# A change to a kernel

A Trainium2 kernel in raw Bass. Each change is traced through the code before it is run; then its result is given, and at the end why.

## The inputs

From the reference program:

~~~python
D_MODEL = 1024
BATCH = 1
SEQ = 256
DEPTH = 2
N_MIXERS = 3
HEAD_DIM = 64
DIFF_HEADS = D_MODEL // (2 * HEAD_DIM)
ATTN_QBLOCK = 128
DIL_HEADS = D_MODEL // HEAD_DIM
DIL_PATTERNS = ((128, 1), (512, 4), (2048, 16))
DIL_QBLOCK = 64
RWKV_HEADS = D_MODEL // HEAD_DIM
DECAY_LORA = 64
AAA_LORA = 64
GATE_LORA = 128
MEM_LEN = 256
XATT_HEADS = 4
D_FF = 2816
CONV_WIDTH = 3
ALPHA = (2 * DEPTH) ** 0.25
BETA = (8 * DEPTH) ** -0.25
LN_EPS = 1e-5
GN_EPS = 64e-5
NEG_INF = -1e30
N_A = len(range(0, DEPTH, N_MIXERS))
N_B = len(range(1, DEPTH, N_MIXERS))
N_C = len(range(2, DEPTH, N_MIXERS))
GRID_W = 64
CTX_LEN = 256
N_MIXERS_2 = 2
EPS = 1e-6
SSD_EXPAND = 2
D_INNER = SSD_EXPAND * D_MODEL
SSD_HEADDIM = 64
SSD_HEADS = D_INNER // SSD_HEADDIM
SSD_GROUPS = 8
SSD_HPG = SSD_HEADS // SSD_GROUPS
SSD_STATE = 128
SSD_CONV_K = 5
SSD_CHUNK = 64
SSD_GN = SSD_GROUPS * SSD_STATE
SSD_CONV_DIM = D_INNER + 2 * SSD_GN
SSD_PROJ_DIM = D_INNER + SSD_CONV_DIM + 2 * SSD_HEADS
def setup_inputs(seed=0):
    out = dict(first_inputs(seed))
    for name, value in second_inputs(seed + 1).items():
        if name != "x":
            out[name + "_2"] = value
    return out
def setup_inputs(seed=0):
    import zlib
    import numpy as np
    out = dict(_drawn_inputs(seed))
    spreads = {}
    factors = {'diff_lambda': 5.956, 'ssd_d_skip_2': 8.0}
    for name, (base, spread) in spreads.items():
        noise = np.random.default_rng([zlib.crc32(name.encode()), seed]).standard_normal(out[name].shape)
        drawn = base * np.exp(spread * noise) if base else spread * noise
        out[name] = jnp.asarray(drawn.astype(out[name].dtype))
    for name, factor in factors.items():
        out[name] = (out[name] * factor).astype(out[name].dtype)
    return out
~~~

## The kernel

This version passes the check below. Parts that the changes do not touch are left out, as marked.

~~~python
import math
from contextlib import ExitStack, contextmanager
import concourse.bass as bass
import numpy as np
from concourse import mybir
F32 = mybir.dt.float32
F32R = mybir.dt.float32r
I32 = mybir.dt.int32
ALU = mybir.AluOpType
ACT = mybir.ActivationFunctionType
AX = mybir.AxisListType
P = 128
D = 1024
T = 256
NT = T // P
KC = D // P
# ... lines 17 to 125 left out
def build(nc, slabs, x_in, xT_in, memT_in, ctx_in, pt_in, row_in, ln_in, wdt_in, out):
    with ExitStack() as ctx:
# ... lines 128 to 133 left out
        S = {name: ctx.enter_context(nc.semaphore(name)) for name in SEMS}
# ... lines 135 to 163 left out
        arena = sb("arena", [P, 28672])
# ... lines 165 to 223 left out
        xn = [cut(at, NT, D) for at in (8192, 12288, 4096, 12288)]
# ... lines 225 to 291 left out
        gate_row, bias_row = lnrow[:, 0, :], lnrow[:, 1, :]
# ... lines 293 to 325 left out
            pool.wait_ge(S["x_ready"], L.took("x_ready", 2 * NT))
            bias_load(12)
            pool.memset(tri[:, :, :, :], 1.0).then_inc(S["g_step"], 1)
            pool.wait_ge(S["g_step"], L.own("g_step"))
            for m, (op, sign) in enumerate([(ALU.is_ge, 1), (ALU.is_ge, -1),
                                            (ALU.is_gt, 1), (ALU.is_gt, -1)]):
                pool.affine_select(out=tri[:, m, :, :], in_=tri[:, m, :, :], compare_op=op,
                                   fill=0.0, base=0, pattern=[[-sign * P, NT], [sign, T]],
                                   channel_multiplier=-sign).then_inc(S["consts"], 1)
                pool.wait_ge(S["consts"], L.own("consts"))
            for c in range(4, 32):
                lo_half(c)
            for j in range(6):
                lo_swo(j)
            rstd(second=True)
            lo_swo(6)
            lo_swo(7)
            lo("h0", 0)
            lo("h0", 1)
            rstd()
            rstd()
            los("h0", 2, 1)
            for j in range(11):
                lo("ho0", j)
            lo("pw1", 0)
            lo("pw1", 1)
            rstd()
            rstd()
            for j in range(2, KC):
                lo("pw1", j)
            rstd()
            rstd()
            lo("h1", 0)
            lo("h1", 1)
            rstd()
            pool.wait_ge(S["row_used"], L.took("row_used"))
            bias_load(13)
            rstd()
            los("h1", 2, 1)
            for j in range(11):
                lo("ho1", j)
            for tt in range(NT):
                rstd()
                pool.wait_ge(S["out_ready"], L.took("out_ready"))
                pool.dma_start(out[:, tt, :], x[:, tt, :]).then_inc(S["stored"], 16)
            pool.wait_ge(S["stored"], 16 * NT)
        def more_vector(v, L, step, network, split_x, by_chunks, norm_stats, norm_scale):
            def rms_tile(tt, dst):
                v.wait_ge(S["sq_ready"], L.took("sq_ready", 2))
                v.scalar_tensor_tensor(out=st_var, in0=sq4[:, 2 * tt:2 * tt + 1].to_broadcast([P, 2]),
                                       scalar=EPS, in1=sq4[:, 2 * tt + 1:2 * tt + 2].to_broadcast([P, 2]),
                                       op0=ALU.add, op1=ALU.add).then_inc(S["var_ready"], 1)
                v.wait_ge(S["var_ready"], L.own("var_ready"))
                v.wait_ge(S["rstd_ready"], L.took("rstd_ready"))
                if dst is None:
                    return
                v.tensor_scalar(dst[:, tt, :], x[:, tt, :], st_rstd[:, 0:1], None, ALU.mult) \
                    .then_inc(S["n_ready"], 1)
                v.wait_ge(S["n_ready"], L.own("n_ready"))
            def gains(layer, part, name):
                g = pt[:, PT[name]].unsqueeze(2).to_broadcast([P, KC, 2])
                v.scalar_tensor_tensor(out=modA_v, in0=mod[:, layer, part, :, :], scalar=1.0,
# ... lines 388 to 394 stand in the diff
                for tt in range(NT):
                    for h in range(2):
                        b = 2 * tt + h
                        c = slice(h * 512, (h + 1) * 512)
                        v.wait_ge(full["dve"][b], L.filled(b))
                        t = dist[:, h, :]
                        if bias:
                            v.tensor_tensor(t, bank[b][:, :], bias_row[:, c], ALU.add) \
                                .then_inc(free["dve"][b], 1)
                            v.wait_ge(free["dve"][b], L.freed(b))
                            ins = v.tensor_tensor(t, t, gate_row[:, c], ALU.mult)
                            if b == 3:
                                ins.then_inc(S["row_used"], 1)
                                v.wait_ge(S["row_used"], L.own("row_used"))
                            else:
                                step(ins)
                        elif by_row is not None:
                            v.scalar_tensor_tensor(out=t, in0=bank[b][:, :],
                                                   scalar=by_row[:, tt:tt + 1], in1=gate_row[:, c],
                                                   op0=ALU.mult, op1=ALU.mult) \
                                .then_inc(free["dve"][b], 1)
                            v.wait_ge(free["dve"][b], L.freed(b))
                        else:
                            v.tensor_tensor(t, bank[b][:, :], gate_row[:, c], ALU.mult) \
                                .then_inc(free["dve"][b], 1)
                            v.wait_ge(free["dve"][b], L.freed(b))
                        v.tensor_tensor(x[:, tt, c], x[:, tt, c], t, ALU.add) \
                            .then_inc(S["res_ready"], 1)
                        v.wait_ge(S["res_ready"], L.own("res_ready"))
                    after(tt)
            def rms_var(acc2, width):
                v.tensor_scalar(var2, acc2, 1.0 / width, EPS, ALU.mult, ALU.add) \
                    .then_inc(S["var_ready"], 1)
                v.wait_ge(S["var_ready"], L.own("var_ready"))
            def rms_scale(dst, src, tt):
                v.tensor_scalar(dst[:, tt, :], src[:, tt, :], rstd2[:, tt:tt + 1], None, ALU.mult) \
                    .then_inc(S["n_ready"], 1)
                v.wait_ge(S["n_ready"], L.own("n_ready"))
            gains(0, 1, "nm0")
            v.wait_ge(S["sq_ready"], L.took("sq_ready", NT))
            rms_var(sq[:, 0, :], D)
            v.wait_ge(S["rstd_ready"], L.took("rstd_ready"))
            for tt in range(NT):
                rms_scale(ctxN, ctxN, tt)
            v.wait_ge(S["wdt_hi"], L.took("wdt_hi"))
            v.tensor_tensor(wdt2[:, :, 64:128], wdt, wdt2[:, :, 0:64].bitcast(F32), ALU.subtract) \
                .then_inc(S["wdt_ready"], 1)
            v.wait_ge(S["wdt_ready"], L.own("wdt_ready"))
            for q in range(4):
                v.wait_ge(free["act"][4 + q], marks["ctxT"][4 + q])
                ck = slice(2 * q, 2 * q + 2)
                step(v.tensor_copy(s_hi[:, 0, ck, :], sideT[:, ck, :]))
                v.tensor_tensor(s_lo[:, ck, 0:T], sideT[:, ck, :], s_hi[:, 0, ck, :].bitcast(F32),
                                ALU.subtract).then_inc(S["c_split"], 1)
                v.wait_ge(S["c_split"], L.own("c_split"))
            norm_stats(0, 5)
            norm_scale(0)
            norm_stats(1, 5)
            v.wait_ge(S["sq_ready"], L.took("sq_ready"))
            rms_var(sq[:, 1, 0:1].to_broadcast([P, NT]), D)
            norm_scale(1)
# ... lines 456 to 652 left out
            residual(0, lambda tt: rms_tile(tt, xn[0]), by_row=rstd2)
            network("h0")
            gains(1, 1, "nm1")
            residual(1, lambda tt: rms_tile(tt, xn[1]))
# ... lines 657 to 690 left out
                    step(v.bn_stats(st_bn[:, tt, h, :], vN2[:, tt, h * 512:(h + 1) * 512]))
                step(v.bn_aggr(st_mv[:, tt, :], st_bn[:, tt, :, :]))
                v.tensor_scalar(st_var, st_mv[:, tt, 1:2].to_broadcast([P, 2]), EPS, None,
                                ALU.add).then_inc(S["var_ready"], 1)
                v.wait_ge(S["var_ready"], L.own("var_ready"))
                v.wait_ge(S["rstd_ready"], L.took("rstd_ready"))
                v.tensor_scalar(vN2[:, tt, :], vN2[:, tt, :], st_mv[:, tt, 0:1],
                                st_rstd[:, 0:1], ALU.subtract, ALU.mult).then_inc(S["n_ready"], 1)
                v.wait_ge(S["n_ready"], L.own("n_ready"))
            gains(1, 4, "nf1")
            residual(2, lambda tt: rms_tile(tt, xn[2]), bias=True)
            network("h1")
            def to_out(tt):
                rms_tile(tt, None)
                if tt == 0:
                    v.wait_ge(S["in_ln"], 16 * 8)
                v.scalar_tensor_tensor(out=x[:, tt, :], in0=x[:, tt, :], scalar=st_rstd[:, 0:1],
                                       in1=bias_row, op0=ALU.mult, op1=ALU.mult) \
                    .then_inc(S["out_ready"], 1)
                v.wait_ge(S["out_ready"], L.own("out_ready"))
            residual(3, to_out)
        def context(a, L, copy_out, hi, at):
            if at == 3:
                a.wait_ge(S["in_ctx"], 16)
                a.wait_ge(S["hT_ready"], 2 * FC)
                for tt in range(NT):
                    a.activation(junk[1 + tt], ctxN[:, tt, :], ACT.Square, accum_out=sq[:, 0, tt:tt + 1]) \
                        .then_inc(S["sq_ready"], 1)
                a.wait_ge(S["in_wdt"], 16)
                a.activation(wdt2[:, :, 0:64], wdt, ACT.Copy).then_inc(S["wdt_hi"], 1)
            if at == 8:
                a.wait_ge(S["mod_ready"], L.took("mod_ready"))
                for q in range(4):
                    a.wait_ge(full["act"][4 + q], L.filled(4 + q))
                    for c in range(2):
                        k = 2 * q + c
                        ins = a.activation(sideT[:, k, :], bank[4 + q][:, c * T:(c + 1) * T],
                                           ACT.Identity, scale=modA_v[:, k, 0:1],
                                           bias=mod_col(0, 0, k, 0))
                        if c:
                            ins.then_inc(free["act"][4 + q], 1)
                            L.freed(4 + q)
                        else:
                            ins.then_inc(S["a_step"], 1)
        def more_scalar(a, L, copy_out, proj_T, proj_N, x_to_T, network, hi):
            def mod_out(dst, scale, bias, chunks=KC, func=ACT.Identity):
                for at in range(0, chunks, 8):
                    for q in range(4):
                        a.wait_ge(full["act"][4 + q], L.filled(4 + q))
                        for c in range(2):
                            k = at + 2 * q + c
                            ins = a.activation(dst[:, k, :], bank[4 + q][:, c * T:(c + 1) * T],
                                               func, scale=scale(k),
                                               **({"bias": bias(k)} if bias else {}))
                            if c:
                                ins.then_inc(free["act"][4 + q], 1)
                                L.freed(4 + q)
                            else:
                                ins.then_inc(S["a_step"], 1)
            def modulated(dst, layer, part, s):
                mod_out(dst, lambda k: modA_v[:, k, s:s + 1],
# ... lines 752 to 758 stand in the diff
                a.activation(half_of(c)[:, :, :], half_slab(ring, c), ACT.Copy) \
                    .then_inc(S["hi_ready"], 1)
            def hi_swo(j):
                g = FIRST["swo"] + j
                a.wait_ge(landed[g % RING], 16 * (g // RING + 1))
                for h in range(2):
                    c = slice(h * SLAB // 2, (h + 1) * SLAB // 2)
                    a.activation(w_swo[j % 4][:, c], ring[:, g % RING, c], ACT.Copy) \
                        .then_inc(S["hi_ready"], 1)
            def first_tap(dst, src, j):
                scw, scb = PT["scw"].start + 64 + j, PT["scb"].start + j
                return a.activation(dst, src, ACT.Identity, scale=pt[:, scw:scw + 1],
                                    bias=pt[:, scb:scb + 1])
            for c in range(4):
                hi_half(c)
            copy_out(4, dtT[:, 0:T], bank[4][:, 0:T])
            for tt in range(NT):
                a.wait_ge(S["x_ready"], marks["x_ready"] + 2 * (tt + 1))
                a.activation(junk[tt], x[:, tt, :], ACT.Square, accum_out=sq[:, 1, tt:tt + 1]) \
                    .then_inc(S["sq_ready"], 1)
            for j in range(4):
                copy_out(j, gate_row[:, j * T:(j + 1) * T], bank[j][:, T:2 * T])
            modulated(xlat, 0, 0, 1)
            a.activation(expA, row[:, ROW["a_log"]], ACT.Exp).then_inc(S["a_step"], 1)
            for j in range(24 + 2):
                if j == 1:
                    copy_out(7, dtT[:, T:2 * T], bank[7][:, 0:T])
                if j < 24:
                    a.wait_ge(full["act"][j % 4], L.filled(j % 4))
                    first_tap(cpre[:, j % 4, :], bank[j % 4][:, :], j).then_inc(S["pre0_ready"], 1)
                    hi_half(j + 4)
                if j == 3:
                    a.wait_ge(S["abs_ready"], L.took("abs_ready"))
                    a.activation(tmp[5], tmp[4], ACT.Exp, scale=-1.0).then_inc(S["e_ready"], 1)
                if j >= 2:
                    k = j - 2
                    b = 4 + k % 4
                    if k < 16:
                        copy_out(b, xsN[:, :, k * P:(k + 1) * P],
                                 bank[b][:, :].rearrange("p (n c) -> p n c", n=4))
                    else:
                        copy_out(b, bN[:, :, (k - 16) * P:(k - 15) * P],
                                 bank[b][:, 0:256].rearrange("p (n c) -> p n c", n=2))
                if j == 7:
                    a.wait_ge(S["cum_ready"], L.took("cum_ready"))
                    a.activation(eN, cumN, ACT.Exp).then_inc(S["ean_ready"], 1)
                if j < 24:
                    a.wait_ge(free["dve"][j % 4], marks["conv"][j % 4] + j // 4 + 1)
                    if j < 16:
                        a.activation(cact[:, j % 4, :], cpre[:, j % 4, :], ACT.Silu) \
                            .then_inc(S["cact_ready"], 1)
                    else:
                        a.activation(bT[:, j - 16, :], cpre[:, j % 4, T:2 * T], ACT.Silu) \
                            .then_inc(S["a_step"], 1)
                        a.activation(cact[:, j % 4, 0:T], cpre[:, j % 4, 0:T], ACT.Silu) \
                            .then_inc(S["cact_ready"], 1)
            for j in range(4):
                a.wait_ge(full["act"][j], L.filled(j))
                for c in range(2):
                    part = slice(c * T, (c + 1) * T)
                    first_tap(cpre[:, j, part], bank[j][:, part], 24 + 2 * j + c) \
                        .then_inc(S["pre0_ready" if c else "a_step"], 1)
                for c in (28 + 2 * j, 29 + 2 * j):
                    if c < 32:
                        hi_half(c)
                a.wait_ge(free["dve"][j], marks["conv"][j] + 7)
                a.activation(cT[:, 2 * j:2 * j + 2, :], cpre[:, j, :].rearrange(
                    "p (c t) -> p c t", c=2), ACT.Silu).then_inc(
                        S["conv_done" if j == 3 else "a_step"], 1)
            for g in range(SG):
                copy_out(4 + g % 4, h0T[:, g, :])
            def turned(g):
                a.wait_ge(S["yz_ready"], L.took("yz_ready"))
                for tt in range(NT):
                    ins = a.activation(junk_y[:, 2 * g + tt, :], ring_y[g % 2][:, tt, :],
                                       ACT.Square, accum_out=ssum[:, tt, g:g + 1])
                    ins.then_inc(S["sq_ready" if tt else "a_step"], 1)
                snw = PT["snw"].start + 2 * g
                a.wait_ge(full["act"][7], L.filled(7))
                for c in range(2):
                    a.activation(yT_hi[:, 2 * g + c, :], bank[7][:, c * T:(c + 1) * T], ACT.Copy,
                                 scale=pt[:, snw + c:snw + c + 1]) \
                        .then_inc(S["y_hi" if c else "a_step"], 1)
            for q in range(SH):
                g = q // 4
                a.wait_ge(free["dve"][q % 2], marks["heads2"][q % 2] + q // 2 + 1)
                a.activation(seg[:, q % 2, :], seg[:, q % 2, :], ACT.Exp) \
                    .then_inc(S["dec_ready"], 1)
                if q % 4 == 0:
                    a.wait_ge(full["act"][2], L.filled(2))
                    for n, (c0, c1, at) in enumerate([(0, 256, 0), (384, 512, 256), (0, 128, 384),
                                                      (256, 512, 512)]):
                        ins = a.activation(gT[:, g % 2, at:at + c1 - c0], bank[2][:, c0:c1],
                                           ACT.Copy)
                        if n == 3:
                            ins.then_inc(free["act"][2], 1)
                            L.freed(2)
                        else:
                            ins.then_inc(S["a_step"], 1)
                if q % 4 == 1:
                    a.wait_ge(full["act"][3], L.filled(3))
                    a.activation(ring_z[g % 2],
                                 bank[3][:, :].rearrange("p (t c) -> p t c", t=NT),
                                 ACT.Silu).then_inc(free["act"][3], 1)
                    L.freed(3)
                if q % 4 == 3 and g >= 1:
                    turned(g - 1)
                if q == SH - 2:
                    hi_swo(0)
            a.wait_ge(free["dve"][6], marks["inter"])
            for j in range(1, 4):
                hi_swo(j)
            turned(SG - 1)
            for j in range(4, 8):
                hi_swo(j)
            hi("h0", 0)
            hi("h0", 1)
            def row_squares(n):
                for tt in range(NT):
                    for h in range(2):
                        c = slice(h * 512, (h + 1) * 512)
                        a.wait_ge(S["res_ready"], L.took("res_ready"))
                        a.activation(xn[n][:, tt, c], x[:, tt, c], ACT.Square, scale=1.0 / 32,
# ... lines 882 to 890 stand in the diff
            def diagonals(j):
                for k in range(CONF_K):
                    w = pt[:, PT["dww"].start + k * KC + j:PT["dww"].start + k * KC + j + 1]
                    ins = a.activation(diag[j][:, k, :], ident[:, :], ACT.Copy, scale=w)
                    ins.then_inc(S["diag_ready" if k == CONF_K - 1 else "a_step"], 1)
# ... lines 896 to 904 stand in the diff
                    hi("pw1", j + 2)
                a.wait_ge(full["act"][j % 4], L.filled(j % 4))
                a.activation(uraw[:, j, 0:T], bank[j % 4][:, 0:T], ACT.Identity,
                             bias=pt[:, pb1 + j:pb1 + j + 1]).then_inc(S["a_step"], 1)
                a.activation(uraw[:, j, T:2 * T], bank[j % 4][:, T:2 * T], ACT.Sigmoid,
                             bias=pt[:, pb1 + 8 + j:pb1 + 9 + j]).then_inc(free["act"][j % 4], 1)
                L.freed(j % 4)
            diagonals(1)
            for j in range(PE_CONV):
                b = PT["dwb"].start + j
                copy_out(j, vT[:, j, :], bank[j][:, 0:T], bias=pt[:, b:b + 1])
            clg, clb = PT["clg"].start, PT["clb"].start
            for tt in range(NT):
                for q in range(2):
                    b = 4 + 2 * tt + q
                    copy_out(b, vN2[:, tt, q * 512:(q + 1) * 512])
            mod_out(wT, lambda k: pt[:, clg + k:clg + k + 1], lambda k: pt[:, clb + k:clb + k + 1],
                    func=ACT.Silu)
# ... lines 923 to 940 stand in the diff
                            for c in range(2):
                                k = at + 2 * q + c
                                ins = pe.transpose(
                                    bank[4 + q][:, c * T + tt * P:c * T + (tt + 1) * P],
# ... lines 945 to 957 stand in the diff
                    if c % 4 == 3:
                        fill(ins, b, "act")
                marks.setdefault("gate", []).append(mark("act"))
            def network(stage):
                for_rounds("act")
                marks[stage] = mark("act")
                pairs = split_pairs()
                with L.rounds(5, {("act", q): 1 for q in range(4)} | {("took", "lo_ready"): 8}):
                    for u in range(4):
                        col_T_split(stage, u, u, waits=pairs if u == 0 else None)
                for u in range(2):
                    col_T_split(stage, 20 + u, u)
            def half(c, dst, hi_, lo_, new, waits=None):
                if new:
                    pe.wait_ge(S["lo_ready"], L.took("lo_ready"))
                wh, wl = half_of(c), half_slab(w_lo, c)
                for k in range(KC):
                    if waits and k % 2 == 0:
                        pe.wait_ge(S[waits], L.took(waits))
                    ins = pe.matmul(dst, wh[:, k, :], hi_(k), start=(k == 0), stop=False)
                    begun(ins, k == 0 and c % 2 == 0 and waits != "c_split" and (c >= 4 or not new))
                    pe.matmul(dst, wh[:, k, :], lo_(k), start=False, stop=False)
                    ins = pe.matmul(dst, wl[:, k, :], hi_(k), start=False, stop=(k == KC - 1))
                return ins
            ctx = (lambda k: s_hi[:, 0, k, :], lambda k: s_lo[:, k, 0:T])
            lat = (lambda k: s_hi[:, 1, k, :], lambda k: s_lo[:, k, T:2 * T])
            both = (lambda k: s_hi[:, :, k, :],
                    lambda k: s_lo[:, k, :].rearrange("p (s t) -> p s t", s=2))
            def time_steps(b, src):
                pe.wait_ge(free_of(b), frees(b))
                for k in range(KC):
                    pe.matmul(bank[b][:, 0:T], wdt2[:, k, :], src[0](k), start=(k == 0), stop=False)
                    ins = pe.matmul(bank[b][:, 0:T], wdt2[:, k, :], src[1](k), start=False,
                                    stop=(k == KC - 1))
                fill(ins, b, "act")
            def turn(src, tt):
                if tt == 0:
                    for b_ in (4, 5, 6, 7):
                        pe.wait_ge(free_of(b_), frees(b_))
                pe.wait_ge(S["n_ready"], L.took("n_ready"))
                for q in range(4):
                    for c in range(2):
                        k = 2 * q + c
                        ins = pe.transpose(bank[4 + q][:, c * T + tt * P:c * T + (tt + 1) * P],
                                           src[:, tt, k * P:(k + 1) * P], ident[:, :])
                    if tt:
                        fill(ins, 4 + q, "act")
            pe.wait_ge(S["wdt_ready"], L.took("wdt_ready"))
            pe.wait_ge(S["c_split"], L.took("c_split", 4))
            time_steps(4, ctx)
            for c in range(4):
                pe.wait_ge(free_of(c), frees(c))
                half(c, bank[c][:, 0:T], *ctx, True)
                if c == 1:
                    turn(xn2, 0)
            for j in range(4):
                for c in (2 * j, 2 * j + 1):
                    ins = pe.matmul(bank[j][:, T + (c % 2) * P:T + (c % 2 + 1) * P],
                                    mod_col(0, 2, c, 1).to_broadcast([P, P]), ident[:, :],
                                    start=True, stop=True)
                fill(ins, j, "act")
            marks.setdefault("gate", []).append(mark("act"))
            turn(xn2, 1)
            marks["latT"] = mark("act")
            for b_ in (0, 1, 2, 3):
                pe.wait_ge(free_of(b_), frees(b_))
            marks["conv"] = mark("dve")
            for j in range(24 + 2):
# ... lines 1026 to 1041 left out
                if j == 6:
                    pe.wait_ge(S["dA_ready"], L.took("dA_ready"))
                    pe.wait_ge(S["consts"], L.took("consts", 4))
                    for b_ in (5, 6):
                        pe.wait_ge(free_of(b_), frees(b_))
# ... lines 1047 to 1089 left out
            for b_ in (0, 1, 2, 3, 4, 5, 6, 7):
                pe.wait_ge(free_of(b_), frees(b_))
# ... lines 1092 to 1118 left out
                        fill(ins, 2, "act")
                    if j == 1:
                        col_N("sz", g, 3, "act", xlat)
                    if j == 3 and g >= 1:
                        turn_y(g - 1)
                if q >= 2:
                    k = q - 2
                    h, p = k % 4, k % 2
                    pe.wait_ge(S["m_ready"], L.took("m_ready"))
                    if h == 0:
                        pe.wait_ge(free_of(4), frees(4))
                    m = mT[:, p, :]
                    for tt, parts in enumerate([[(0, 0, 0), (1, 0, 384), (1, 1, 512)],
                                                [(0, 0, 128), (0, 1, 256), (1, 1, 640)]]):
                        for n, (d, st, at) in enumerate(parts):
                            xa = st * 256 + h * 64
                            ins = pe.matmul(bank[4][:, tt * 256 + h * 64:tt * 256 + (h + 1) * 64],
                                            m[:, at:at + P], xdt[:, (k // 4) % 2, d, xa:xa + 64],
                                            start=(n == 0), stop=(n == 2))
                    if h == 3:
                        fill(ins, 4, "dve")
                    elif k == SH - 3:
                        ins.then_inc(S["m_used"], 1)
                    if h == 0:
                        for d in range(2):
                            pe.wait_ge(free_of(5 + d), frees(5 + d))
                            for tt in range(NT):
                                ins = pe.matmul(bank[5 + d][:, tt * 256:(tt + 1) * 256],
                                                cT[:, k // 4, tt * P:(tt + 1) * P],
                                                h0T[:, k // 4, d * 256:(d + 1) * 256],
                                                start=True, stop=True)
                            fill(ins, 5 + d, "dve")
            marks["inter"] = mark("dve")[6]
            for b_ in (0, 1, 2, 3):
                pe.wait_ge(free_of(b_), frees(b_))
            def swo_tile(j, tt, ks, hs, begins):
                s = (FIRST["swo"] + j) % RING
                wh = w_swo[j % 4][:, :].rearrange("p (k c) -> p k c", k=2)
                wl = w_lo[:, s, :].rearrange("p (k c) -> p k c", k=2)
                t = slice(tt * P, (tt + 1) * P)
                for k in ks:
                    sh, sl = yT_hi[:, 2 * j + k, t], yT_lo[:, 2 * j + k, t]
                    first, end = j == 0 and k == 0, j == 7 and k == 1
                    for n, (st, w) in enumerate([(sh, wh), (sh, wl), (sl, wh)]):
                        for h in hs:
                            ins = pe.matmul(bank[2 * tt + h][:, :], st,
                                            w[:, k, h * 512:(h + 1) * 512],
                                            start=(first and n == 0), stop=(end and n == 2))
                            begun(ins, begins and k == ks[0] and n == 0 and h == hs[0])
                            if end and n == 2:
                                fill(ins, 2 * tt + h, "dve")
            for j in range(6):
                if j == 1:
                    turn_y(SG - 1)
                pe.wait_ge(S["lo_ready"], L.took("lo_ready", 2))
                for k in range(2):
                    for tt in range(NT):
                        swo_tile(j, tt, (k,), (0, 1), k == 0 and tt == 0)
            pe.wait_ge(free_of(7), frees(7))
            for j in (6, 7):
                pe.wait_ge(S["lo_ready"], L.took("lo_ready", 2))
                swo_tile(j, 0, (0, 1), (0, 1), j == 6)
# ... lines 1181 to 1194 stand in the diff
                col_T_split("pw1", j, j % 4, waits=None if j else pairs)
            for j in range(PE_CONV):
                pe.wait_ge(S["u_ready"], L.took("u_ready"))
                pe.wait_ge(S["diag_ready"], L.took("diag_ready"))
                pe.wait_ge(free_of(j), frees(j))
                mid = CONF_K // 2
                for n, o in enumerate([0] + [o for o in range(-mid, mid + 1) if o]):
                    lo, hi = max(0, -o), GRID_W - max(0, o)
                    ins = pe.matmul(along_row(bank[j][:, 0:T], lo, hi), diag[j][:, mid + o, :],
                                    along_row(uT[:, j, :], lo + o, hi + o), start=(n == 0),
                                    stop=(n == CONF_K - 1))
                fill(ins, j, "act")
            for k in range(KC):
                if k < PE_CONV:
                    pe.wait_ge(free_of(k), frees(k))
                else:
                    pe.wait_ge(S["v_ready"], L.took("v_ready"))
                for tt in range(NT):
                    b = 4 + 2 * tt + k // 4
                    if k % 4 == 0:
                        pe.wait_ge(free_of(b), frees(b))
                    ins = pe.transpose(bank[b][:, (k % 4) * P:(k % 4 + 1) * P],
                                       vT[:, k, tt * P:(tt + 1) * P], ident[:, :])
                    if k % 4 == 3:
                        fill(ins, b, "act")
# ... lines 1220 to 1228 stand in the diff
        @block.sync
        def _(sp):
            sp.dma_start(xT, xT_in).then_inc(S["in_xT"], 16)
            for g in range(SLABS):
                if g >= RING:
                    sp.wait_ge(S["slab_begun"], g - 2)
                sp.dma_start(ring[:, g % RING, :], slabs[SOURCE[g]]).then_inc(landed[g % RING], 16)
        @block.tensor
        def _(pe):
            L = Ledger(pe, S)
            last = {}
            def free_of(b):
                return free[last.get(b, "act")][b]
            def frees(b):
                return L.now((last.get(b, "act"), b))
            def fill(ins, b, first, then=None):
                ins.then_inc(full[first][b], 1)
                last[b] = then or first
                L.up((last[b], b))
            def for_rounds(reader):
                for b in range(4):
                    pe.wait_ge(free_of(b), frees(b))
                    last[b] = reader
            def slab(stage, u, i=0):
                g = FIRST[stage] + u
                pe.wait_ge(landed[g % RING], 16 * (g // RING + 1) + i * 16)
                return ring[:, g % RING, :]
            def begun(ins, first, slabs=1):
                if first and slabs:
                    ins.then_inc(S["slab_begun"], slabs)
            def col_T(stage, u, b, reader, src, i=0):
                w = slab(stage, u, i).rearrange("p (k c) -> p k c", k=KC)
                pe.wait_ge(free_of(b), frees(b))
                for ch in range(2):
                    for k in range(KC):
                        ins = pe.matmul(bank[b][:, ch * T:(ch + 1) * T],
                                        w[:, k, ch * P:(ch + 1) * P], src[:, k, :],
                                        start=(k == 0), stop=(k == KC - 1))
                        begun(ins, ch == 0 and k == 0)
                fill(ins, b, reader)
            def col_N(stage, u, b, reader, src, i=0):
                w = slab(stage, u, i).rearrange("p (k c) -> p k c", k=KC)
                pe.wait_ge(free_of(b), frees(b))
                for tt in range(NT):
                    for k in range(KC):
                        ins = pe.matmul(bank[b][:, tt * 256:(tt + 1) * 256],
                                        src[:, k, tt * P:(tt + 1) * P], w[:, k, :],
                                        start=(k == 0), stop=(k == KC - 1))
                        begun(ins, tt == 0 and k == 0)
                fill(ins, b, reader)
            def pair(stage, u):
                pe.wait_ge(S["lo_ready"], L.took("lo_ready", 2))
                return (FIRST[stage] + u) % RING
            def col_T_half(stage, u, ch, b, src=(x_hi, x_lo), used_up=False, waits=None):
                if ch == 0:
                    pair(stage, u)
                    pe.wait_ge(free_of(b), frees(b))
                s = (FIRST[stage] + u) % RING
                wh = w_hi[:, s, :].rearrange("p (k c) -> p k c", k=KC)
                early = stage in ("f0", "f1")
                wl = (w_hi[:, (s - 1) % RING, :] if early else w_lo[:, s, :]) \
# ... lines 1290 to 1325 left out
            def rows_split(stage, src=(h_hi, h_lo), n_slabs=FC // 2, ready=("hT_ready", 2), hook=None):
                for b_ in (0, 1, 2, 3):
                    pe.wait_ge(free_of(b_), frees(b_))
# ... lines 1329 to 1364 left out
            def rows(stage, n, src):
                for b_ in (0, 1, 2, 3):
                    pe.wait_ge(free_of(b_), frees(b_))
# ... lines 1368 to 1424 left out
            def cross(layer):
                project_split("T", f"xq{layer}", turned_x())
                for b_ in (0, 1, 2, 3):
                    pe.wait_ge(free_of(b_), frees(b_))
# ... lines 1429 to 1488 left out
            def network(layer):
# ... lines 1490 to 1497 left out
                for b_ in (5, 6):
                    pe.wait_ge(free_of(b_), frees(b_))
                    last[b_] = "act"
# ... lines 1501 to 1522 left out
            for b_ in (0, 1, 2, 3):
                pe.wait_ge(free_of(b_), frees(b_))
# ... lines 1525 to 1536 left out
            for h in range(DIFF_HEADS + 3):
# ... lines 1538 to 1549 left out
                if h >= 3:
                    g = h - 3
                    for b_ in (g % 2, 2):
                        pe.wait_ge(free_of(b_), frees(b_))
# ... lines 1554 to 1587 left out
            for b_ in (0, 1, 2, 3):
                pe.wait_ge(free_of(b_), frees(b_))
# ... lines 1590 to 1643 left out
            for b_ in (6, 7):
                pe.wait_ge(free_of(b_), frees(b_))
# ... lines 1646 to 1778 left out
        def _(v):
# ... lines 1780 to 1840 left out
            def gated(i, u, conv):
                b = u
                v.wait_ge(free["act"][b], L.up(("raw", b)))
                gate, val = raw[:, u, 0:T], raw[:, u, T:2 * T]
                j = i * 4 + u
                if conv is not None:
                    w = lambda t: pt_col(PT[f"cw{conv}"].start + t * FC, j)
                    p = pre[:, u, :]
                    step(v.tensor_scalar(p, gate, w(1), pt_col(PT[f"cb{conv}"].start, j), ALU.mult,
                                         ALU.add))
                    step(v.scalar_tensor_tensor(out=p[:, 1:T], in0=gate[:, 0:T - 1], scalar=w(0),
                                                in1=p[:, 1:T], op0=ALU.mult, op1=ALU.add))
                    v.scalar_tensor_tensor(out=p[:, 0:T - 1], in0=gate[:, 1:T], scalar=w(2),
# ... lines 1854 to 2096 left out
        def _(a):
            L = Ledger(a, S)
            def copy_out(b, dst, src=None, **kw):
                a.wait_ge(full["act"][b], L.filled(b))
                a.activation(dst, bank[b][:, :] if src is None else src,
                             ACT.Copy if not kw else ACT.Identity, **kw).then_inc(free["act"][b], 1)
                L.freed(b)
# ... lines 2104 to 2107 left out
            def proj_T(dst, stage):
                for u in range(4):
                    ahead_of(stage, u)
                    copy_out(u, dst[:, 2 * u:2 * u + 2, :])
            def proj_N(dst, stage):
                for u in range(4):
                    ahead_of(stage, u)
                    copy_out(u, dst[:, :, 256 * u:256 * (u + 1)],
# ... lines 2116 to 2150 left out
            def while_norm(kind, stage, dst, then):
                def out(u, b):
                    if kind == "T":
                        copy_out(b, dst[:, 2 * u:2 * u + 2, :])
                    else:
                        copy_out(b, dst[:, :, 256 * u:256 * (u + 1)],
# ... lines 2157 to 2165 left out
            def cross(layer):
# ... lines 2167 to 2179 left out
                for h in range(XH):
                    copy_out(h, xPT[:, h, :])
# ... lines 2182 to 2188 left out
            def network(func, conv, layer):
                net, out_ = (f"f{layer}", f"fo{layer}") if conv else (f"h{layer}", f"ho{layer}")
                def ada_out(u):
                    copy_out(5 + u % 2, modR[:, u, :], bank[5 + u % 2][:, 0:256])
# ... lines 2193 to 2200 left out
                def one(i, u):
# ... lines 2202 to 2206 left out
                    copy_out(u, raw[:, u, :])
# ... lines 2208 to 2228 left out
                for j in range(1 if conv else 2, 11):
                    if conv and layer == 1:
                        context(a, L, copy_out, hi, j)
# ... lines 2232 to 2255 left out
            for h in range(DIFF_HEADS + 3):
# ... lines 2257 to 2274 left out
                if 0 <= h - 2 < DIFF_HEADS:
                    copy_out(h % 2, aT[:, h % 2, :])
# ... lines 2277 to 2280 left out
                if h < DIFF_HEADS and h % 2:
                    copy_out(3, xkT[0][:, h - 1:h + 1, :])
# ... lines 2283 to 2305 left out
            for q in range(pairs + 3):
                for hh in range(2):
# ... lines 2308 to 2316 left out
                    if hh and q >= 3:
                        k = q - 3
                        copy_out(6 + k % 2, goT[:, k, :].rearrange("p (j b a) -> p a b j", j=16, b=4),
                                 bank[6 + k % 2][:, 0:T].rearrange("p (a b j) -> p a b j", a=4, b=4))
                    if 2 <= q < pairs + 2:
                        for c in range(2):
                            copy_out(4 + c, gPT[:, 2 * (q % 2) + hh, c * 512:(c + 1) * 512])
# ... lines 2324 to 2330 left out
            more_scalar(a, L, copy_out, proj_T, proj_N, x_to_T, network, hi)
# ... lines 2332 to 2402 left out
~~~

## The check

Each version is built for the chip and then run in the instruction-level simulator with its race detector on. The run must end, and the outputs must be finite and agree with the reference within bounds. A version can fail by a data race, a semaphore race, a deadlock, NaN or inf, wrong values, a read of memory that it has not written, or a refusal by the build. The simulator fills memory that was never written with NaN and refuses most reads of bytes that still belong to an earlier tile.

## Change 1, to the kernel above

~~~diff
--- before.py
+++ after.py
@@ -388,7 +388,7 @@
                                        in1=g, op0=ALU.add, op1=ALU.mult).then_inc(S["mod_ready"], 1)
                 v.wait_ge(S["mod_ready"], L.own("mod_ready"))
             def residual(n, after, bias=False, by_row=None):
-                for b in (0, 1, 2, 3) if n == 0 else (4, 5):
+                for b in (0, 1, 2, 3) if n == 0 else (0, 1):
                     v.wait_ge(free["act"][b], marks["gate"][n][b])
                 if bias:
                     v.wait_ge(S["in_ln"], 16 * 7)
@@ -752,7 +752,7 @@
                         lambda k: mod_col(layer, part, k, s))
             def gate_out():
                 for h in range(2):
-                    copy_out(4 + h, gate_row[:, h * 512:(h + 1) * 512])
+                    copy_out(h, gate_row[:, h * 512:(h + 1) * 512])
             def hi_half(c):
                 g = FIRST["sxb"] + c // 2
                 a.wait_ge(landed[g % RING], 16 * (g // RING + 1))
@@ -882,9 +882,9 @@
                                      accum_out=sq4[:, 2 * tt + h:2 * tt + h + 1]) \
                             .then_inc(S["sq_ready"], 1)
             row_squares(0)
+            gate_out()
             a.wait_ge(S["mod_ready"], L.took("mod_ready"))
             modulated(xT, 0, 3, 1)
-            gate_out()
             network(ACT.Silu, False, 0)
             hi("pw1", 0)
             hi("pw1", 1)
@@ -896,9 +896,9 @@
             a.wait_ge(S["hT_ready"], L.now("hidden"))
             diagonals(0)
             row_squares(1)
+            gate_out()
             a.wait_ge(S["mod_ready"], L.took("mod_ready"))
             modulated(xT, 1, 0, 1)
-            gate_out()
             pb1 = PT["pb1"].start
             for j in range(KC):
                 if j + 2 < KC:
@@ -923,18 +923,20 @@
             hi("h1", 0)
             hi("h1", 1)
             row_squares(2)
+            gate_out()
             a.wait_ge(S["mod_ready"], L.took("mod_ready"))
             modulated(xT, 1, 3, 1)
-            gate_out()
             network(ACT.Silu, False, 1)
             row_squares(3)
         def more_tensor(pe, L, free_of, frees, fill, slab, begun, col_T, col_T_split, col_N, rows,
                         rows_split, tokens_to_T, project, for_rounds, mark, split_pairs):
-            def to_T(src, chunks=KC):
+            def to_T(src, chunks=KC, between=None):
                 for at in range(0, chunks, 8):
                     for b_ in (4, 5, 6, 7):
                         pe.wait_ge(free_of(b_), frees(b_))
                     for tt in range(NT):
+                        if tt and between:
+                            gate(*between)
                         if at == 0:
                             pe.wait_ge(S["n_ready"], L.took("n_ready"))
                         for q in range(4):
@@ -945,13 +947,11 @@
                                     src[:, tt, k * P:(k + 1) * P], ident[:, :])
                             if tt:
                                 fill(ins, 4 + q, "act")
-                for b_ in (4, 5, 6, 7):
-                    pe.wait_ge(free_of(b_), frees(b_))
             def gate(layer, part):
-                for b_ in (4, 5):
+                for b_ in (0, 1):
                     pe.wait_ge(free_of(b_), frees(b_))
                 for c in range(KC):
-                    b = 4 + c // 4
+                    b = c // 4
                     ins = pe.matmul(bank[b][:, (c % 4) * P:(c % 4 + 1) * P],
                                     mod_col(layer, part, c, 1).to_broadcast([P, P]), ident[:, :],
                                     start=True, stop=True)
@@ -1181,14 +1181,12 @@
             swo_tile(6, 1, (0, 1), (0, 1), False)
             for h in range(2):
                 swo_tile(7, 1, (0, 1), (h,), h == 0)
-            to_T(xn[0])
+            to_T(xn[0], between=(0, 5))
             marks["xh0"] = mark("act")
-            gate(0, 5)
             network("h0")
             rows_split("ho0")
-            to_T(xn[1])
+            to_T(xn[1], between=(1, 2))
             marks["xpw1"] = mark("act")
-            gate(1, 2)
             marks["pw1"] = mark("act")
             pairs = split_pairs()
             for j in range(KC):
@@ -1220,9 +1218,8 @@
             marks["vN"] = mark("act")
             to_T(vN2)
             rows("pw2", 4, wT)
-            to_T(xn[2])
+            to_T(xn[2], between=(1, 5))
             marks["xh1"] = mark("act")
-            gate(1, 5)
             network("h1")
             rows_split("ho1")
         marks = {}
~~~

### Trace

1. The hunks, in order.
- `residual`: for n > 0 VectorE waits `free["act"][0..1]` instead of `[4..5]`, against `marks["gate"][n]`.
- `gate_out`: ScalarE copies banks 0, 1 (was 4, 5) into `gate_row`.
- Three ScalarE sites: `gate_out()` moves from after `modulated` to directly after `row_squares(n)`, n = 0, 1, 2.
- `to_T`: new argument `between`; at tt = 1 it runs `gate(*between)` before the `n_ready` wait. Its trailing loop of four waits on banks 4 to 7 is deleted, for every caller.
- `gate`: banks 0, 1 instead of 4, 5.
- Three callers pass `between` and drop the separate `gate`. The call `to_T(vN2)`, followed by `rows("pw2", 4, wT)`, is unchanged in text.

2. Are banks 0 and 1 free when `gate(0, 5)` writes them? The swo tiles end with `fill(ins, 2 * tt + h, "dve")`, so `last[0]` and `last[1]` are "dve". `gate` waits `free_of(b)`, i.e. `free["dve"][0]` and `[1]`. `residual(0)` at tt = 0 increments both on the instruction that reads the bank. The matmul therefore starts after VectorE has finished with banks 0 and 1, while VectorE may go on with banks 2 and 3. The Trainium skill's PSUM page names a collision only within one bank and quadrant, so no bank conflict arises here. Before the second and third gate, banks 0 to 3 were filled by `rows_split` and `rows` for `residual(1)` and `residual(2)`, whose frees are likewise on the instruction that reads the bank.

3. Can `gate_out` overwrite `gate_row` while `residual(0)` still needs it at tt = 1? `row_squares(0)` takes `S["res_ready"]` four times, for b = 0, 1, 2, 3. For each b, VectorE reads `gate_row[:, c]`, waits for that instruction through `free["dve"][b]`, and then issues the add that increments `res_ready`. The fourth take therefore follows all four reads. `gate_out` stands after it, so the write is ordered. For n = 2 the multiply by `gate_row` precedes the add, with a wait on `row_used` or through `step`; the body of `step` is not printed, but the add reads the same `t`.

4. Does the new order deadlock? PE: transposes of tt = 0 after the first `n_ready`, then gate, then the second `n_ready`. That first `n_ready` needs two `sq_ready` from ScalarE for tt = 0 and `rstd_ready`. ScalarE continues its squares for tt = 1, which need banks 2, 3 already filled. It then waits `full["act"][0]`, which `gate` supplies with no need of ScalarE. VectorE's `rms_tile(1)` needs the squares, not `gate_out`. The chain has no cycle.

5. Do the counts agree? Per bank, PE fills bank 0 for "act" once in `gate`, then in `network`. ScalarE consumes it once in `gate_out`, then in its network. On banks 4 to 7 PE fills once in `to_T` and ScalarE consumes once in `modulated`. `marks["gate"][1]` is taken after both fills, and index 0 still belongs to the four-bank gate of the first mixer, so `residual(1)` waits on banks 0, 1 with the right entry. `marks["xh0"]` is now taken after the gate, but that raises only banks 0, 1. `network` calls `for_rounds("act")` first, so banks 0, 1 are waited on through "act" and 2, 3 through "dve".

6. What went with the deleted waits? They made PE wait until ScalarE had emptied banks 4 to 7. Two things hung on them: reuse of those banks, and completion of whatever ScalarE wrote from them.
Bank reuse: the next `to_T` starts with its own waits on 4, 5, 6, 7, and the vT transposes wait `free_of(b)` at `k % 4 == 0`. That part closes.
Completion of the destination: in the three calls with `between`, the destination is `xT`. PE does not multiply by `xT` directly afterwards; `network` and pw1 use split operands with `pairs = split_pairs()` passed as waits to `col_T_split`. The body of `split_pairs` is unprinted, but its result gates the consumption of the split chunks.

7. The fourth call has no such intermediary. PE runs:
`to_T(vN2)`
`rows("pw2", 4, wT)`
`wT` is written by ScalarE in `mod_out(wT, ..., func=ACT.Silu)`. For q = 0, that waits `full["act"][4]`, then writes `wT[:, 0, :]` with `a_step` and `wT[:, 1, :]` with `free["act"][4]`. q = 1 writes k = 2, 3 with bank 5, and q = 3 writes k = 6, 7 with bank 7. The only signals that PE consumed from these writes were `free["act"][4..7]`, in the deleted loop.

8. Is another wait left between? After the change PE issues the last transposes (tt = 1, c = 1, q = 3), fills bank 7, and enters `rows`. Its printed head is `for b_ in (0, 1, 2, 3): pe.wait_ge(free_of(b_), frees(b_))`. The last act fills of these banks were the convolution outputs, copied to `vT` by ScalarE before `mod_out`; bank 0's free was even required by the vT transposes. Such values were reached long before `wT` is written, so these four waits do not cover it. The remaining lines of `rows` are left out; it receives only `stage`, `n` and `src`, with no `ready` argument such as `rows_split` has. Slab arrival comes from DMA semaphores, which say nothing about ScalarE.

9. Does queue order help? ScalarE and TensorE are separate engines; the Trainium skill's architecture page says that they run in parallel and synchronize only through semaphores. After bank 7's fill, ScalarE still has at least the two Silu chunks from bank 7 to write, while PE may already load `wT` for pw2. So read and write of `wT` are unordered. Even if slab or timing delays let the values come right, nothing orders the pair.

10. Could it surface first as something else? The locations are in the arena, which other tensors have used; a stale read would give wrong values, but the detector is on and the pair is unordered whatever the timing. Earlier changed places (steps 2 to 5) closed, so no fault is met sooner.

11. Forecast. The move of the gate to banks 0, 1 and the earlier `gate_out` hold. The deletion of the trailing waits in `to_T` drops the only printed order between ScalarE's Silu writes of `wT` and the pw2 matmuls that read it. A data race on `wT` in SBUF is expected. The reservation is the unprinted body of `rows`, which could hold a wait of its own.

Verdict before the run: it fails with a data race (chance of passing: 12 in 100).

### Result

The version failed with a data race.

~~~text
RaceCondition: Single-core race (core 0)
WRITE(arena) without proper synchronization with prior op READ(arena) which is PE instruction #11081, but this WRITE is only synchronized with PE instructions through #11073.
Prior Instruction I-10426 :  PE Matmult out=[dt.float32@bank1_set:[[512, 128], [1, 512]]] in=[dt.float32@ring_set+6656:[[8192, 128], [1, 512]], dt.float32@arena_set+12288:[[28672, 128], [1, 128]]] start_tensor_calc=True stop_tensor_calc=False tile_size=(128, 128) tile_position=(0, 0) 
Current Instruction I-17331 : ACT Activation wait:S[full_act4]>=40 out=[dt.float32@arena_set+12288:[[28672, 128], [1, 256]]] in=[dt.float32@bank4_set:[[512, 128], [1, 256]], dt.float32@pt_set+792:[[816, 128], [1, 1]], dt.float32@pt_set+784:[[816, 128], [1, 1]], 0] func=ActivationFunctionType.Silu  update:S[a_step]++1
~~~

## Trying a fix

Steps 6 to 9 found it: bank 4's Silu write of `wT` (I-17331, `arena_set+12288`) is unordered with pw2's `wT` read (PE #11081, I-10426, bank 1). Waits on banks 4 to 7 before `rows` cure it; the three `between` calls read split operands and need none.

~~~diff
--- before.py
+++ after.py
@@ -1218,4 +1218,6 @@
             marks["vN"] = mark("act")
             to_T(vN2)
+            for b_ in (4, 5, 6, 7):
+                pe.wait_ge(free_of(b_), frees(b_))
             rows("pw2", 4, wT)
             to_T(xn[2], between=(1, 5))
~~~

Each bank's free stands on the second of its two Silu writes, behind the first on the same ScalarE queue, so four waits cover all eight chunks of `wT`. ScalarE needs nothing from pw2 to supply them, so no cycle arises, and no count changes. The remaining risk is the h1 gate, which comes after pw2 and may have been hidden; it follows the pattern of h0, but its bias row and the unprinted split waits leave some doubt. Chance of passing: 88 in 100.

The patched version passed the check.

The run confirms that the four restored waits cure the fault (no chip run). It tests the three `between` calls only together; that they need no wait rests on the left-out body of `split_pairs`. All four banks are awaited before pw2's first matmul, which gives up any overlap of pw2 with the Silu writes. The end of `to_T` could hold the loop instead, at the price of the waits that the change removed elsewhere.

## Why change 1 failed

The deciding rule, from the Trainium skill's architecture page, is that engines synchronize only through semaphores. Before the change the trailing loop of `to_T` protected these lines: `mod_out` puts the increment of `free["act"][4 + q]` on the second activation of each bank, so waiting for a free bank also meant waiting for written `wT`. A chip would be harmed too: pw2 could multiply bytes that Silu has not yet written.

The trace in hindsight. The forecast of a data race on `wT` was right, and step 7 decided it.

One clause of step 8 is false: that the last act fills of all of banks 0 to 3 were convolution outputs. `PE_CONV` is not printed, but ScalarE's printed code calls only `diagonals(0)` and `diagonals(1)`, each of which increments `diag_ready` once, and PE takes one `diag_ready` for each convolution. So at most banks 0 and 1 last held convolution outputs, and banks 2 and 3 last held pw1 outputs, freed by the Sigmoid activations. The conclusion of step 8 stands, since it needs only that those frees precede `mod_out`. The unprinted body of `rows` was the stated doubt, and the message settles it: nothing there orders the matmul after the Silu write.

The patched version passes with the moved gates of steps 2 to 5 and without waits after the three `xT` calls of step 6, so the check accepts them together.

To carry over. When a shared helper loses a trailing wait on bank frees, check for each caller whether that wait also told the next reader that the evacuated data had been written, since one caller may read the result directly.
